# A change to a kernel

A Trainium2 kernel in Tile. Each change is traced through the code before it is run; then its result is given, and at the end why.

## The inputs

From the reference program:

~~~python
D_MODEL = 1024
BATCH = 1
SEQ = 4096
DEPTH = 1
D_MIX = D_MODEL
NORM_EPS = 1e-6
GLA_HEADS = 4
GLA_DK = 64
GLA_DV = 128
GLA_KW = GLA_HEADS * GLA_DK
GLA_VW = GLA_HEADS * GLA_DV
GLA_GATE_RANK = 16
GLA_TAU = 16.0
GLA_CHUNK = 64
RWKV_HEAD = 64
RWKV_W = D_MIX - GLA_VW
RWKV_HEADS = RWKV_W // RWKV_HEAD
RWKV_DECAY_RANK = 64
RWKV_A_RANK = 64
RWKV_GN_EPS = 64e-5
GLA_SPLITS = (GLA_KW, GLA_KW, GLA_VW, GLA_GATE_RANK, GLA_VW)
RWKV_SHIFT_SPLITS = (RWKV_W, RWKV_W, RWKV_W, RWKV_DECAY_RANK, RWKV_A_RANK)
GLA_IN = sum(GLA_SPLITS)
RWKV_SHIFT_W = sum(RWKV_SHIFT_SPLITS)
RWKV_IN = RWKV_SHIFT_W + RWKV_W
IN_WIDTH = GLA_IN + RWKV_IN
kernel_name = "hymba_gla_rwkv7_hybrid"
_drawn_inputs = setup_inputs
def setup_inputs(seed: int = 0) -> dict:
    key = jax.random.key(seed)
    ks = jax.random.split(key, 20)
    n = jax.random.normal
    L = DEPTH
    return {
        "x": n(ks[0], (BATCH, SEQ, D_MODEL), jnp.float32),
        "norm_w": 1.0 + 0.05 * n(ks[1], (L, D_MODEL), jnp.float32),
        "w_in": n(ks[2], (L, D_MODEL, IN_WIDTH), jnp.float32) * D_MODEL ** -0.5,
        "gla_gate_up": n(ks[3], (L, GLA_GATE_RANK, GLA_KW), jnp.float32) * GLA_GATE_RANK ** -0.5,
        "gla_gate_bias": 0.1 * n(ks[4], (L, GLA_KW), jnp.float32),
        "gla_norm_w": 1.0 + 0.05 * n(ks[5], (L, GLA_DV), jnp.float32),
        "rwkv_mu": jax.random.uniform(ks[6], (L, RWKV_SHIFT_W), jnp.float32),
        "rwkv_w0": jax.random.uniform(ks[7], (L, RWKV_W), jnp.float32, -6.0, -1.0),
        "rwkv_w_up": 0.1 * n(ks[8], (L, RWKV_DECAY_RANK, RWKV_W), jnp.float32),
        "rwkv_a0": 0.1 * n(ks[9], (L, RWKV_W), jnp.float32),
        "rwkv_a_up": 0.1 * n(ks[10], (L, RWKV_A_RANK, RWKV_W), jnp.float32),
        "rwkv_k_k": 0.85 + 0.05 * n(ks[11], (L, RWKV_W), jnp.float32),
        "rwkv_k_a": 1.0 + 0.05 * n(ks[12], (L, RWKV_W), jnp.float32),
        "rwkv_r_k": 0.1 * n(ks[13], (L, RWKV_HEADS, RWKV_HEAD), jnp.float32),
        "rwkv_ln_w": 1.0 + 0.05 * n(ks[14], (L, RWKV_W), jnp.float32),
        "rwkv_ln_b": 0.02 * n(ks[15], (L, RWKV_W), jnp.float32),
        "w_out": n(ks[16], (L, D_MIX, D_MODEL), jnp.float32) * D_MIX ** -0.5,
        "final_norm_w": 1.0 + 0.05 * n(ks[17], (D_MODEL,), jnp.float32),
    }
def setup_inputs(seed=0):
    import zlib
    import numpy as np
    out = dict(_drawn_inputs(seed))
    spreads = {}
    factors = {'gla_gate_bias': 3.511,
     'gla_norm_w': 2.685,
     'rwkv_w_up': 4.182,
     'rwkv_a0': 4.006,
     'rwkv_k_k': 3.057,
     'rwkv_k_a': 2.926,
     'rwkv_ln_w': 3.357,
     'rwkv_ln_b': 7.878}
    for name, (base, spread) in spreads.items():
        noise = np.random.default_rng([zlib.crc32(name.encode()), seed]).standard_normal(out[name].shape)
        drawn = base * np.exp(spread * noise) if base else spread * noise
        out[name] = __import__('jax').numpy.asarray(drawn.astype(out[name].dtype))
    for name, factor in factors.items():
        out[name] = (out[name] * factor).astype(out[name].dtype)
    return out
~~~

## The kernel

This version passes the check below.

~~~python
import math
from contextlib import ExitStack
import concourse.bass as bass
import concourse.tile as tile
from concourse import bass_isa, mybir
from concourse.masks import make_identity
from concourse._compat import with_exitstack
F32 = mybir.dt.float32
F16 = mybir.dt.float16
I32 = mybir.dt.int32
U8 = mybir.dt.uint8
AF = mybir.ActivationFunctionType
ALU = mybir.AluOpType
AX = mybir.AxisListType
PSUM = bass.MemoryType.PSUM
DRAM = bass.MemoryType.DRAM
P = 128
DM = 1024
KT = 8
TB = 512
C = 64
NW = {"r": 4, "g": 3, "o": 2}
NSA = 1
NXR = 2
NEWTON = {"a": "a", "g": "a", "c": "c"}
NM = {"g": 5, "r": 5}
STEP = 4
LAG = 2.3
XL = 0.0
PB = {"inr": 1, "ing": 1, "ino": 1, "ch": 1, "y": 1, "ab": 2, "g": 1}
NC = TB // C
DECAY = math.exp(-0.5)
W_WA = 0
W_R, W_RK, W_RV, W_RG = 1, 5, 9, 13
W_Q, W_K, W_V, W_GG = 17, 19, 21, 25
NWT = 29
PK_MU = 0
PK_W0 = 13
PK_A0 = 17
PK_KK = 21
PK_KA = 25
PK_RK = 29
PK_LW = 33
PK_LB = 37
PK_GB = 41
PK_GN = 43
PK_NW = 44
PK_FN = 52
NPK = 60
CK_BONES = 0
CK_GONES = 32
CK_C64 = 64
CK_MC = 128
CK_MG = 256
CK_SM = 384
CK_GM = 896
NCK = 1408
@with_exitstack
def hymba_kernel(ctx, tc, xT, wt, wg, wo, wua, gup, pk, ck, out):
    nc = tc.nc
    nc.scalar.preload_act_table_set("exp_and_others")
    NT = out.shape[1]
    NB = NT // TB
    one = ctx.enter_context(tc.tile_pool(name="one", bufs=1))
    wp = ctx.enter_context(tc.tile_pool(name="wp", bufs=1))
    big = ctx.enter_context(tc.tile_pool(name="big", bufs=1))
    un = ctx.enter_context(tc.tile_pool(name="un", bufs=1))
    rt = ctx.enter_context(tc.tile_pool(name="rt", bufs=1))
    dr = ctx.enter_context(tc.tile_pool(name="dr", bufs=1, space=DRAM))
    psp = ctx.enter_context(tc.tile_pool(name="psp", bufs=1, space=PSUM))
    TABLES = ("pkt", "scl", "invs", "hinv", "mu_s", "omu_s", "carry", "wosc", "woinv", "gnh")
    now = [0.0]
    streams = []
    ready, used, busy = {}, {}, {}
    def parts(ap):
        if ap.tensor.name.rsplit("_", 1)[0] in TABLES:
            return []
        if ap.space == DRAM:
            return [(ap.tensor.name, 0)]
        a = ap.start_partition()
        return [(ap.tensor.name, h) for h in range(a // 64, (a + ap.shape[0] - 1) // 64 + 1)]
    def place(eng, t, d):
        q = busy.setdefault(eng, [])
        while q and q[0][1] < now[0] - 100:
            q.pop(0)
        i = 0
        for i, (a, e) in enumerate(q):
            if t + d <= a:
                break
            t = max(t, e)
        else:
            i = len(q)
        q.insert(i, (t, t + d))
        return t
    def account(eng, out, ins, d, lag):
        rdy = lambda k: (lambda r: r[0] - 0.1 if r[1] == eng and eng in "VSG" else r[0])(ready.get(k, (0.0, "")))
        t = max([0.0] + [rdy(k) for a in ins for k in parts(a)]
                + [used.get(k, 0.0) for k in parts(out)]
                + [rdy(k) for k in parts(out) if eng != "T"])
        if eng == "T":
            t = max(t, now[0])
            now[0] = t + d
        else:
            t = place(eng, t, d)
        for a in ins:
            for k in parts(a):
                used[k] = max(used.get(k, 0.0), t + d + 0.1)
        for k in parts(out):
            ready[k] = (t + d + lag, eng)
    RATE = {"V": (0.07, 1 / 960), "S": (0.2, 1 / 1400), "G": (0.07, 1.6 / 960)}
    class Engine:
        def __init__(self, name, eng):
            self.name, self.eng = name, eng
        def __getattr__(self, op):
            f = getattr(self.eng, op)
            def call(*a, **kw):
                aps = [x for x in list(a) + list(kw.values()) if isinstance(x, bass.AP)]
                if aps:
                    o, ins = aps[0], aps[1:]
                    n = max(math.prod(x.shape) // max(x.shape[0], 1) for x in aps)
                    if self.name == "T":
                        r = ins[-1] if op == "matmul" else ins[0]
                        n = math.prod(r.shape) // r.shape[0] if op == "matmul" else r.shape[0]
                        account("T", o, ins, n * (4 if r.dtype == F32 else 1) / 2400, 0.25)
                    elif self.name == "D":
                        b = math.prod(o.shape) * (2 if o.dtype == F16 else 4)
                        account("D", o, ins, max(0.06, b / 3.6e5), LAG)
                    else:
                        fix, per = RATE[self.name]
                        account(self.name, o, ins, fix + n * per, 0.2)
                return f(*a, **kw)
            return call
    def after(*what):
        t = 0.0
        for x in what:
            if isinstance(x, tuple):
                r = ring.get((x[0], F32))
                for i in range(x[1] if r else 0):
                    y = r[1][(r[0] + i) % len(r[1])]
                    t = max([t] + [used.get(k, 0.0) for k in parts(y)])
            else:
                t = max([t] + [ready.get(k, (0.0, ""))[0] for k in parts(x)])
        return t
    def spawn(gen, prio):
        streams.append([prio, 0.0, None, gen])
    def run():
        while streams:
            can = [s for s in streams if s[2] is None or s[2]()]
            go = [s for s in can if s[1] <= now[0]]
            if not go:
                now[0] = min(s[1] for s in can)
                continue
            s = min(go, key=lambda s: s[0])
            try:
                y = next(s[3])
            except StopIteration:
                streams.remove(s)
                continue
            s[1], s[2] = (now[0], y) if callable(y) else (y, None)
    V, S, G, T, D = (Engine(n, e) for n, e in (("V", nc.vector), ("S", nc.scalar), ("G", nc.gpsimd), ("T", nc.tensor), ("D", nc.sync)))
    ring = {}
    def sb(pool, shape, dt, tag, bufs=1):
        key = (tag, dt)
        if key not in ring:
            ring[key] = [0, [pool.tile(shape, dt, tag=f"{tag}_{i}", name=f"{tag}_{i}") for i in range(bufs)]]
        r = ring[key]
        t = r[1][r[0] % len(r[1])]
        r[0] += 1
        return t
    def tmp():
        return sb(rt, [P, TB], F32, "xr", NXR)
    f4 = lambda t: t.rearrange("p (c t) -> p c t", c=4)
    f3 = lambda t: t.rearrange("p (c t) -> p c t", c=NC)
    xp = [[sb(big, [P, 2, 2, TB], F16, f"x16_{i}_{k}") for k in range(KT // 2)] for i in range(2)]
    x16 = [[x[k // 2][:, k % 2] for k in range(KT)] for x in xp]
    mfree = {k: [sb(big, [P, TB], F32, f"mg{k}{i}") for i in range(n)] for k, n in NM.items()}
    xfirst = (mfree["g"] + mfree["r"])[:KT]
    wot = lambda: sb(wp, [P, 2, KT, P], F16, "wo", NW["o"])
    for k in range(KT):
        D.dma_start(xfirst[k], xT[P * k:P * k + P, 0:TB])
    pkt = sb(one, [P, NPK], F32, "pkt")
    D.dma_start(pkt, pk)
    mc = sb(one, [P, 4, P], U8, "mc")
    mg = sb(one, [P, 4, P], U8, "mg")
    bones = sb(one, [P, 32], F32, "bones")
    gones = sb(one, [P, 32], F32, "gones")
    c64 = sb(one, [P, 64], F32, "c64")
    smask = sb(one, [P, TB], U8, "smask")
    gmask = sb(one, [P, TB], U8, "gmask")
    D.dma_start(bones, ck[:, CK_BONES:CK_BONES + 32])
    D.dma_start(gones, ck[:, CK_GONES:CK_GONES + 32])
    D.dma_start(c64, ck[:, CK_C64:CK_C64 + 64])
    ident = sb(one, [P, P], F32, "ident")
    make_identity(nc, ident)
    wuat = sb(one, [P, 512], F32, "wuat")
    D.dma_start(wuat, wua)
    gupt = sb(one, [P, 256], F32, "gupt")
    G.memset(gupt, 0.0)
    for g in range(4):
        D.dma_start(gupt[32 * g:32 * g + 16, :], gup)
    half_p = sb(one, [P, 12], F32, "half_p")
    V.tensor_scalar_mul(half_p, pkt[:, PK_W0:PK_W0 + 12], 0.5)
    hka = sb(one, [P, 8], F32, "hka")
    V.tensor_scalar_mul(hka[:, 0:4], pkt[:, PK_KA:PK_KA + 4], 0.5)
    V.tensor_scalar(hka[:, 4:8], pkt[:, PK_KA:PK_KA + 4], -0.5, 1.0, ALU.mult, ALU.add)
    omu = sb(one, [P, 13], F32, "omu")
    V.tensor_scalar(omu, pkt[:, PK_MU:PK_MU + 13], -1.0, 1.0, ALU.mult, ALU.add)
    mu_s = sb(one, [P, 13], F32, "mu_s")
    omu_s = sb(one, [P, 13], F32, "omu_s")
    invs = sb(one, [P, 32], F32, "invs")
    hinv = sb(one, [P, 32], F32, "hinv")
    carry = sb(one, [P, 13], F32, "carry")
    V.memset(carry, 0.0)
    gnh = sb(one, [P, 4], F32, "gnh")
    Sst = [sb(one, [P, 64], F32, f"Sst{p}") for p in range(4)]
    Gst = [sb(one, [P, P], F32, f"Gst{j}") for j in range(2)]
    for t in Sst + Gst:
        G.memset(t, 0.0)
    NBUF = 2
    De = [sb(un, [P, NC, P], F32, f"De{i}") for i in range(NBUF)]
    Do = [sb(un, [P, NC, P], F32, f"Do{i}") for i in range(NBUF)]
    Nb = [sb(un, [P, NC, P], F32, f"Nb{i}") for i in range(NBUF)]
    TT = [sb(un, [P, NC, 64], F32, f"TT{i}") for i in range(NBUF)]
    SC = [sb(un, [P, 4, P], F32, f"SC{i}") for i in range(1)]
    for i in range(NBUF):
        G.memset(De[i], 0.0)
        V.memset(Do[i], 0.0)
        G.memset(Nb[i], 0.0)
        V.memset(TT[i], 0.0)
    G.memset(SC[0], 0.0)
    def pow2(mx, s_out, i_out):
        b = sb(rt, [P, 4], F32, "pw", 4)
        V.tensor_scalar_max(b[:, 0:1], mx, 1e-30)
        V.tensor_scalar(b[:, 1:2].bitcast(I32), b[:, 0:1].bitcast(I32), 0x7F800000, None, ALU.bitwise_and)
        V.tensor_scalar(s_out.bitcast(I32), b[:, 1:2].bitcast(I32), -1.0, float(268 << 23), ALU.mult, ALU.add)
        V.tensor_scalar(i_out.bitcast(I32), b[:, 1:2].bitcast(I32), float(-(14 << 23)), None, ALU.add)
    def absmax_scale(src, s_out, i_out):
        m = sb(rt, [P, 2], F32, "am", 4)
        V.tensor_reduce(m[:, 0:1], src, op=ALU.max, axis=AX.XY if len(src.shape) == 3 else AX.X, apply_absolute_value=True)
        G.partition_all_reduce(m[:, 1:2], m[:, 0:1], P, bass_isa.ReduceOp.absmax)
        pow2(m[:, 1:2], s_out, i_out)
    raws = [xp[1][i].rearrange("p k a t -> p (k a t)").bitcast(F32).rearrange("p (k t) -> p k t", k=KT) for i in range(4)]
    hls = [wot(), wot()]
    wdr = [dr.tile([2, P, KT, P], F16, tag=f"wdr{i}", name=f"wdr{i}") for i in range(NWT + KT)]
    wgs = sb(one, [P, 2, KT, 32], F16, "wgs")
    scl = sb(one, [P, 40], F32, "scl")
    wosc = sb(one, [P, KT], F32, "wosc")
    woinv = sb(one, [P, KT], F32, "woinv")
    nwx = sb(one, [P, 10], F32, "nwx")
    split_done = set()
    def split(src, sc, h, l):
        S.activation(h, src, AF.Copy, scale=sc)
        V.scalar_tensor_tensor(l, src, sc, h, ALU.mult, ALU.subtract)
    def get_w(i, st="g"):
        if i not in split_done:
            yield lambda: i in split_done
        if st == "o":
            if done["W"] < NWT + KT:
                yield lambda: done["W"] == NWT + KT
            w = wot()
            w = [w[:, 0], w[:, 1]]
        else:
            w = [sb(wp, [P, KT, P], F16, "w" + st, NW[st]) for _ in range(2)]
        for a in range(2):
            D.dma_start(w[a], wdr[i][a])
        return w
    def load_raw(n, i):
        D.dma_start(raws[n % 4], wt[i] if i < NWT else wo[i - NWT])
    def split_w(n, i):
        raw, hl = raws[n % 4], hls[n % 2]
        if i >= NWT:
            k = i - NWT
            absmax_scale(raw, wosc[:, k:k + 1], woinv[:, k:k + 1])
            split(raw, wosc[:, k:k + 1], hl[:, 0], hl[:, 1])
        else:
            iv = invs[:, i:i + 1]
            absmax_scale(raw, scl[:, i:i + 1], iv)
            split(raw, scl[:, i:i + 1], hl[:, 0], hl[:, 1])
            V.tensor_scalar(iv, iv, nwx[:, 9:10], 0.125 if W_Q <= i < W_K else 1.0, ALU.mult, ALU.mult)
            if W_R <= i < W_RG or i == W_WA:
                j = i - 1 if i else 12
                V.tensor_tensor(mu_s[:, j:j + 1], pkt[:, j:j + 1], iv, ALU.mult)
                V.tensor_tensor(omu_s[:, j:j + 1], omu[:, j:j + 1], iv, ALU.mult)
            elif i >= W_GG or W_RG <= i < W_Q:
                V.tensor_scalar_mul(hinv[:, i:i + 1], iv, 0.5)
                if i >= W_GG:
                    h = i - W_GG
                    V.tensor_tensor(gnh[:, h:h + 1], hinv[:, i:i + 1], pkt[:, PK_GN:PK_GN + 1], ALU.mult)
        D.dma_start(wdr[i].rearrange("a p k t -> p a (k t)"), hl.rearrange("p a k t -> p a (k t)"))
        split_done.add(i)
        done["W"] += 1
    def w_order():
        a = [W_WA] + [w + p for p in range(4) for w in (W_RK, W_R, W_RV, W_RG)]
        g = [x for j in range(2) for x in (W_K + j, W_Q + j, W_V + 2 * j, W_V + 2 * j + 1, W_GG + 2 * j, W_GG + 2 * j + 1)]
        o = []
        while a or g:
            o += a[:3] + g[:2]
            a, g = a[3:], g[2:]
        return o + [NWT + n for n in range(KT)]
    def newton(src, mul, add, mx, st):
        v = sb(rt, [P, P], F32, "nv" + NEWTON[st])
        y = sb(rt, [P, P], F32, "ny" + st)
        t = sb(rt, [P, P], F32, "nt" + NEWTON[st])
        if mx is not None:
            V.tensor_scalar_max(v, src, mx)
        else:
            V.tensor_scalar(v, src, mul, add, ALU.mult, ALU.add)
        V.tensor_scalar(t.bitcast(I32), v.bitcast(I32), 1, None, ALU.logical_shift_right)
        V.tensor_scalar(y.bitcast(I32), t.bitcast(I32), -1.0, float(0x5F1FFFF9), ALU.mult, ALU.add)
        for a, c in ((-0.703952253, 1.681913948), (-0.5, 1.5000003)):
            V.tensor_tensor(t, y, y, ALU.mult)
            V.scalar_tensor_tensor(t, t, a, v, ALU.mult, ALU.mult)
            V.scalar_tensor_tensor(y, t, c, y, ALU.add, ALU.mult)
        return y
    def stat_mm(ps, ones, src):
        for g in range(4):
            T.matmul(ps[32 * g:32 * g + 32, 0:P], lhsT=ones, rhs=src[:, P * g:P * g + P], start=True, stop=True)
    def bcast(rows, heads, o, st):
        d = sb(dr, [heads, 4, P], F32, "bcd" + st, 2)
        if heads == 2:
            D.dma_start(d.rearrange("h g t -> g h t"), rows[0:P:16])
        else:
            D.dma_start(d[0], rows[0:P:32])
        n = P // heads
        D.dma_start(o, d.rearrange("h g t -> h (g t)").unsqueeze(1).broadcast_to((heads, n, TB)))
    def pbank(tag):
        return sb(psp, [P, TB], F32, tag, PB[tag])
    def x_block(b):
        acc = sb(rt, [P, TB], F32, "xacc")
        for k in range(KT):
            xr = sb(rt, [P, TB], F32, "xr", NXR)
            if b > 0:
                D.dma_start(xr, xT[P * k:P * k + P, TB * b:TB * b + TB])
            x = xr if b > 0 else xfirst[k]
            if k == 0:
                S.activation(acc, x, AF.Square)
            else:
                S.activation(xr, x, AF.Square)
                (G if b > 0 else V).tensor_tensor(acc, acc, xr, ALU.add)
        yield after(acc, ("ino", 1))
        ps = pbank("ino")
        stat_mm(ps, gones, acc)
        y = newton(ps[:, 0:P], 1.0 / DM, 1e-6, None, "g")
        rb = sb(rt, [P, TB], F32, "xacc")
        bcast(y, 1, rb, "x")
        xs = x16[b % 2]
        for k in range(KT):
            if b > 0:
                t = sb(rt, [P, TB], F32, "xr", NXR)
                D.dma_start(t, xT[P * k:P * k + P, TB * b:TB * b + TB])
            else:
                t = xfirst[k]
            V.scalar_tensor_tensor(t, t, nwx[:, k:k + 1], rb, ALU.mult, ALU.mult)
            S.copy(xs[k][:, 0, :], t)
            V.tensor_tensor(xs[k][:, 1, :], t, xs[k][:, 0, :], ALU.subtract)
        done["X0"] += 1
        yield now[0]
    def proj(w, xs, st="g"):
        yield after(w[0], xs[STEP - 1], ("in" + st, 1))
        ps = pbank("in" + st)
        for n, (a, c) in enumerate(((0, 0), (0, 1), (1, 0))):
            for k in range(KT):
                if k % STEP == 0 and n + k > 0:
                    yield after(w[a], xs[k + STEP - 1])
                T.matmul(ps, lhsT=w[a][:, k, :], rhs=xs[k][:, c, :], start=(n == 0 and k == 0), stop=(n == 2 and k == KT - 1))
        return ps
    def shift(ps, j, o):
        a = sb(rt, [P, TB + 1], F32, "sa", NSA)
        S.copy(a[:, 0:1], carry[:, j:j + 1])
        S.activation(a[:, 1:TB + 1], ps, AF.Copy, scale=mu_s[:, j:j + 1])
        V.scalar_tensor_tensor(o, ps, omu_s[:, j:j + 1], a[:, 0:TB], ALU.mult, ALU.add)
        S.copy(carry[:, j:j + 1], a[:, TB:TB + 1])
        return o
    lo, hi = slice(0, 64), slice(64, 128)
    def rwkv_ab(u, p, b, xs, WA):
        de, do, nb, tt = De[u % NBUF], Do[u % NBUF], Nb[u % NBUF], TT[u % NBUF]
        cs_ = slice(P * p, P * p + P)
        tA = lambda tag, n=1: sb(rt, [P, TB], F32, tag, n)
        rk = shift((yield from proj((yield from get_w(W_RK + p, "r")), xs, "r")), 4 + p, tA("rk"))
        rn = tA("rn")
        S.activation(rn, rk, AF.Square, scale=pkt[:, PK_KK + p:PK_KK + p + 1])
        yield after(("ab", 1))
        pz = pbank("ab")
        T.matmul(pz, lhsT=wuat[0:64, cs_], rhs=WA[0:64, :], start=True, stop=True)
        E = tA("E")
        S.activation(E, pz, AF.Tanh, scale=0.5, bias=half_p[:, p:p + 1])
        G.tensor_scalar(E, E, 0.5, 0.5, ALU.mult, ALU.add)
        V.tensor_tensor_scan(E, smask, E, 0.0, ALU.mult, ALU.add)
        EP = sb(rt, [P, NC, C + 1], F32, "EP", 1)
        G.memset(EP[:, :, 0:1], 1.0)
        S.activation(EP[:, :, 1:C + 1], f3(E), AF.Exp, scale=-DECAY)
        S.activation(E, E, AF.Exp, scale=DECAY)
        EM = f3(E)
        PC = sb(rt, [P, NC, 1], F32, "PC", 3)
        V.tensor_copy(PC, EP[:, :, C:C + 1])
        yield after(("ab", 1))
        pa = pbank("ab")
        T.matmul(pa, lhsT=wuat[64:128, cs_], rhs=WA[64:128, :], start=True, stop=True)
        ta = tA("ta")
        S.activation(ta, pa, AF.Tanh, scale=0.5, bias=half_p[:, 4 + p:5 + p])
        kf = tA("kf")
        G.tensor_scalar(kf, ta, hka[:, p:p + 1], hka[:, 4 + p:5 + p], ALU.mult, ALU.add)
        V.tensor_tensor(kf, kf, rk, ALU.mult)
        yield after(rn, ("ab", 1))
        pst = pbank("ab")
        stat_mm(pst, bones, rn)
        bcast(newton(pst[:, 0:P], None, None, 1e-24, "a"), 2, rn, "a")
        V.scalar_tensor_tensor(rn, rk, pkt[:, PK_KK + p:PK_KK + p + 1], rn, ALU.mult, ALU.mult)
        V.scalar_tensor_tensor(ta, ta, 1.0, rn, ALU.add, ALU.mult)
        r = shift((yield from proj((yield from get_w(W_R + p, "r")), xs, "r")), p, tA("r"))
        bk = sb(un, [P, NC, P], F32, "bk", 2)
        yield lambda: done["C"] >= u - 1
        for q_, d_ in ((lo, de), (hi, do)):
            V.tensor_tensor(d_[q_, :, 64:128], f3(r)[q_], EP[q_, :, 1:C + 1], ALU.mult)
        for q_, ob, ok in ((lo, lo, hi), (hi, hi, lo)):
            V.tensor_tensor(bk[q_, :, ok], f3(kf)[q_], EM[q_], ALU.mult)
        V.scalar_tensor_tensor(r, r, pkt[:, PK_RK + p:PK_RK + p + 1], kf, ALU.mult, ALU.mult)
        for q_, d_ in ((lo, de), (hi, do)):
            V.tensor_tensor(d_[q_, :, 0:64], f3(rn)[q_], EP[q_, :, 0:C], ALU.mult)
        for q_, ob, ok in ((lo, lo, hi), (hi, hi, lo)):
            V.scalar_tensor_tensor(bk[q_, :, ob], f3(ta)[q_], -0.5, EM[q_], ALU.mult, ALU.mult)
        v = shift((yield from proj((yield from get_w(W_RV + p, "r")), xs, "r")), 8 + p, tA("v"))
        yield after(r, ("ab", 1))
        pst = pbank("ab")
        stat_mm(pst, bones, r)
        brow = sb(rt, [P, P], F32, "brow", 1)
        S.copy(brow, pst[:, 0:P])
        bv = tA("bv", 2)
        bcast(brow, 2, bv, "b")
        V.tensor_tensor(bv, bv, v, ALU.mult)
        yield after(bk, de, do, ("ab", 2))
        for c0 in range(0, NC, 4):
            pe = f4(pbank("ab"))
            po = f4(pbank("ab"))
            for i in range(4):
                T.matmul(pe[:, i, :], lhsT=bk[0:64, c0 + i, :], rhs=de[0:64, c0 + i, :], start=True, stop=True)
                T.matmul(po[:, i, :], lhsT=bk[64:128, c0 + i, :], rhs=do[64:128, c0 + i, :], start=True, stop=True)
            cc = slice(c0, c0 + 4)
            V.copy_predicated(nb[0:64, cc, :], mc[0:64], pe[0:64])
            V.copy_predicated(nb[64:128, cc, :], mc[64:128], po[64:128])
            V.copy_predicated(de[64:128, cc, :], mc[64:128], pe[64:128])
            V.copy_predicated(do[0:64, cc, :], mc[0:64], po[0:64])
            yield after(("ab", 2))
        F = sb(rt, [P, 1024], F32, "f4", 1).rearrange("p (k t) -> p k t", k=32)
        nd = sb(dr, [4, NC, 32, 32], F32, "nd", 2)
        for q in range(4):
            h = 32 * (q % 2)
            D.dma_start(nd[q].rearrange("c j i -> j c i"), nb[32 * q:32 * q + 32, :, h:h + 32])
        D.dma_start(F, nd.rearrange("q c j i -> (q c) (j i)").unsqueeze(0).broadcast_to((4, 32, 1024)))
        Tc = sb(rt, [P, 8, 32], F32, "Tc", 1)
        tm = sb(rt, [P, 8, 32], F32, "tm", 1)
        G.memset(Tc, 0.0)
        for g in range(4):
            G.memset(Tc[32 * g:32 * g + 32].rearrange("p m i -> p (m i)")[:, g:256:36], 1.0)
        for j in range(31):
            m, w = j // 4 + 1, 31 - j
            G.tensor_tensor(tm[:, :m, :w], Tc[:, :m, j:j + 1].broadcast_to((P, m, w)),
                            F[:, j:j + 1, j + 1:].broadcast_to((P, m, w)), ALU.mult)
            G.tensor_tensor(Tc[:, :m, j + 1:], Tc[:, :m, j + 1:], tm[:, :m, :w], ALU.add)
        td = sb(dr, [8, 4, 32, 32], F32, "td", 2)
        for g in range(4):
            D.dma_start(td[:, g].rearrange("m q i -> q m i"), Tc[32 * g:32 * g + 32])
        for q in range(4):
            h = 32 * (q % 2)
            D.dma_start(tt[32 * q:32 * q + 32, :, h:h + 32],
                              td[:, :, NC * q:NC * q + NC].rearrange("m g c i -> (m g) c i"))
        for c0 in range(0, NC, 4):
            yield after(("ab", 1))
            pt = f4(pbank("ab"))
            for i in range(4):
                T.transpose(pt[:, i, :], bk[:, c0 + i, :], ident)
            S.copy(bk[:, c0:c0 + 4, :], pt)
        yield after(v, ("ab", 1))
        sv = sb(un, [P, NC, 2, 64], F32, "sv", 2)
        pv = pbank("ab").rearrange("p (c t) -> p c t", c=NC)
        for c in range(NC):
            t_ = slice(C * c, C * c + C)
            T.matmul(pv[64:128, c, :], lhsT=v[0:64, t_], rhs=c64[0:64, :], start=True, stop=True)
            T.matmul(pv[0:64, c, :], lhsT=v[64:128, t_], rhs=c64[64:128, :], start=True, stop=True)
        S.copy(sv[64:128, :, 0, :], pv[64:128])
        S.copy(sv[0:64, :, 1, :], pv[0:64])
        i = W_RG + p
        pg = yield from proj((yield from get_w(i, "r")), xs, "r")
        tg = tA("rgs", 2)
        S.activation(tg, pg, AF.Tanh, scale=hinv[:, i:i + 1])
        V.scalar_tensor_tensor(tg, tg, 1.0, pg, ALU.add, ALU.mult)
        units[u] = (de, do, nb, tt, sv, bk, PC, bv, tg)
        done["A"] += 1
    def rwkv_c(p, b, mgt, st_):
        de, do, nb, tt, sv, bkt, PC, bv, tg = st_
        Ta = sb(rt, [P, NC, 32], F32, "Ta", 1)
        Vs = sb(rt, [P, NC, 32], F32, "Vs", 1)
        yield after(tt, nb)
        for q0 in (0, 64):
            V.transpose(Ta[q0:q0 + 32], tt[q0:q0 + 32, :, 0:32])
        yield after(Ta, ("y", 1))
        pl = pbank("y").rearrange("p (a c t) -> p a c t", a=2, c=NC)
        for c in range(NC):
            for q0 in (0, 64):
                T.matmul(pl[q0 + 32:q0 + 64, 0, c, :], lhsT=nb[q0:q0 + 32, c, 32:64], rhs=Ta[q0:q0 + 32, c, :],
                         start=True, stop=True)
        for q0 in (0, 64):
            V.tensor_copy(Vs[q0 + 32:q0 + 64], pl[q0 + 32:q0 + 64, 0])
        yield after(Vs)
        for c in range(NC):
            for q0 in (0, 64):
                T.matmul(pl[q0:q0 + 32, 1, c, :], lhsT=Vs[q0 + 32:q0 + 64, c, :], rhs=tt[q0 + 32:q0 + 64, c, 32:64],
                         start=True, stop=True)
        for q0 in (0, 64):
            S.copy(tt[q0:q0 + 32, :, 32:64], pl[q0:q0 + 32, 1])
        yield after(tt, bkt, sv, ("y", 1))
        py = pbank("y").rearrange("p (c t) -> p c t", c=NC)
        st = Sst[p]
        S.copy(sv[0:64, 0, 0, :], st[0:64])
        V.tensor_copy(sv[64:128, 0, 1, :], st[64:128])
        dd = ((lo, de, 0), (hi, do, 1))
        for c in range(NC):
            pc = pbank("ch").rearrange("p (a t) -> p a t", a=8)
            for q_, d_, e in dd:
                T.matmul(pc[q_, 0, :], lhsT=d_[:, c, 0:64], rhs=sv[:, c, e, :], start=True, stop=True)
            us = sb(rt, [P, 64], F32, "us", 2)
            S.copy(us, pc[:, 0, :])
            for q_, d_, e in dd:
                T.matmul(py[q_, c, :], lhsT=sv[:, c, e, :], rhs=d_[:, c, 64:128], start=True, stop=False)
            psd = sb(rt, [P, 64], F32, "psd", 2)
            for q_, d_, e in dd:
                S.activation(psd[q_], sv[q_, c, e, :], AF.Copy, scale=PC[q_, c])
            yield after(us) + XL
            for q_, d_, e in dd:
                T.matmul(pc[q_, 1, :], lhsT=tt[q_, c, :], rhs=us[q_], start=True, stop=True)
            S.copy(sv[lo, c, 0, :], pc[lo, 1, :])
            S.copy(sv[hi, c, 1, :], pc[hi, 1, :])
            yield after(sv) + XL
            for q_, d_, e in dd:
                T.matmul(pc[q_, 2, :], lhsT=bkt[:, c, q_], rhs=sv[:, c, e, :], start=True, stop=True)
            for q_, d_, e in dd:
                T.matmul(py[q_, c, :], lhsT=sv[q_, c, e, :], rhs=nb[q_, c, 64:128], start=False, stop=True)
            for q_, d_, e in dd:
                dst = sv[q_, c + 1, e, :] if c < NC - 1 else st[q_]
                V.scalar_tensor_tensor(dst, pc[q_, 2, :], PC[q_, c], psd[q_], ALU.mult, ALU.add)
            yield after(sv, ("ch", 1)) + XL
        y = sb(rt, [P, TB], F32, "cy")
        rs = sb(rt, [P, TB], F32, "crs")
        S.copy(y, py.rearrange("p c t -> p (c t)"))
        S.activation(rs, y, AF.Square)
        yield after(rs, ("ch", 1))
        pst = pbank("ch")
        stat_mm(pst, bones, rs)
        bcast(newton(pst[:, 0:P], 1.0 / 64, 64e-5, None, "c"), 2, rs, "c")
        V.tensor_tensor(y, y, rs, ALU.mult)
        V.scalar_tensor_tensor(y, y, pkt[:, PK_LW + p:PK_LW + p + 1], bv, ALU.mult, ALU.add)
        i = W_RG + p
        G.tensor_scalar(y, y, pkt[:, PK_LB + p:PK_LB + p + 1], hinv[:, i:i + 1], ALU.add, ALU.mult)
        yield lambda: len(mfree["r"]) > 0
        mgt[4 + p] = mfree["r"].pop(0)
        V.tensor_tensor(mgt[4 + p], y, tg, ALU.mult)
        absmax(mgt, 4 + p)
        done["C"] += 1
    def gla_lr(xs):
        yield after(wgs, xs[KT - 1], ("g", 1))
        pr = pbank("g")
        for n, (a, c) in enumerate(((0, 0), (0, 1), (1, 0))):
            for k in range(2):
                for g in range(4):
                    T.matmul(pr[32 * g:32 * g + 32, :], lhsT=wgs[:, a, 2 * g + k, :], rhs=xs[2 * g + k][:, c, :],
                             start=(n == 0 and k == 0), stop=(n == 2 and k == 1))
                yield now[0]
        glr = sb(rt, [P, TB], F32, "glr")
        S.activation(glr, pr, AF.Copy, scale=invs[:, NWT:NWT + 1])
        return glr
    gla = {}
    def gla_proj(j, b, xs):
        n = 2 * b + j
        tG = lambda tag, n=1: sb(rt, [P, TB], F32, tag, n)
        g = gla[n] = {}
        i = W_K + j
        pkk = yield from proj((yield from get_w(i)), xs)
        yield lambda: done["GE"] > n
        ki = g["ki"] = f4(tG("ki"))
        V.scalar_tensor_tensor(ki, f4(pkk), invs[:, i:i + 1], g["bc"], ALU.mult, ALU.mult)
        i = W_Q + j
        pq = yield from proj((yield from get_w(i)), xs)
        qi = g["qi"] = f4(tG("qi"))
        V.scalar_tensor_tensor(qi, f4(pq), invs[:, i:i + 1], g["ep"], ALU.mult, ALU.mult)
        vt = g["vt"] = sb(un, [P, 4, 2 * P], F32, "vt", 1)
        for m in range(2):
            i = W_V + 2 * j + m
            w = yield from get_w(i)
            yield after(w[0], w[1], ("ing", 1))
            ps = f4(pbank("ing"))
            for t in range(4):
                for m_, (a, c) in enumerate(((0, 0), (0, 1), (1, 0))):
                    for k in range(KT):
                        T.matmul(ps[:, t, :], lhsT=xs[k][:, c, P * t:P * t + P], rhs=w[a][:, k, :],
                                 start=(m_ == 0 and k == 0), stop=(m_ == 2 and k == KT - 1))
                    if t < 3 or m_ < 2:
                        yield now[0]
            S.activation(vt[:, :, P * m:P * m + P], ps, AF.Copy, scale=invs[:, i:i + 1])
        done["GV"] += 1
        for e in range(2):
            i = W_GG + 2 * j + e
            pg = yield from proj((yield from get_w(i)), xs)
            yield lambda: done["GH"] >= 2 * n + e - 1
            tg = g[e] = tG("gg", 2)
            S.activation(tg, pg, AF.Tanh, scale=hinv[:, i:i + 1])
            V.scalar_tensor_tensor(tg, tg, 1.0, pg, ALU.add, ALU.mult)
            done["GG"] += 1
    def gla_pair(j, b, mgt, glr):
        n = 2 * b + j
        tG = lambda tag, n=1: sb(rt, [P, TB], F32, tag, n)
        gb = pkt[:, PK_GB + j:PK_GB + j + 1]
        yield after(glr, ("g", 1))
        pz = pbank("g")
        T.matmul(pz, lhsT=gupt[:, P * j:P * j + P], rhs=glr, start=True, stop=True)
        bc, ep = tG("gbc"), tG("gep")
        V.tensor_scalar(bc, pz, gb, 0.0, ALU.add, ALU.min)
        S.activation(ep, pz, AF.Abs, bias=gb)
        S.activation(ep, ep, AF.Exp, scale=-1.0)
        S.activation(ep, ep, AF.Ln, bias=1.0)
        G.tensor_tensor(bc, bc, ep, ALU.subtract)
        V.tensor_tensor_scan(bc, gmask, bc, 0.0, ALU.mult, ALU.add)
        bc, ep = f4(bc), f4(ep)
        nm = sb(rt, [P, 4, 4], F32, "nm", 2)
        mid = bc[:, :, 63:64].rearrange("p c o -> p (c o)")
        G.tensor_scalar(nm[:, 0], mid, -1.0 / 16, None, ALU.mult)
        G.tensor_scalar(nm[:, 1], mid, 1.0 / 16, None, ALU.mult)
        S.activation(nm[:, 2], mid, AF.Exp, scale=1.0 / 16)
        for c in range(4):
            S.activation(ep[:, c], bc[:, c], AF.Exp, scale=1.0 / 16, bias=nm[:, 0, c:c + 1])
            S.activation(bc[:, c], bc[:, c], AF.Exp, scale=-1.0 / 16, bias=nm[:, 1, c:c + 1])
        V.tensor_copy(nm[:, 3], ep[:, :, P - 1:P].rearrange("p c o -> p (c o)"))
        V.tensor_tensor(nm[:, 2, 1:4], nm[:, 2, 1:4], nm[:, 3, 0:3], ALU.mult)
        yield lambda: n in gla
        g = gla[n]
        g["bc"], g["ep"] = bc, ep
        done["GE"] += 1
        yield lambda: done["GV"] > n
        ki, qi, vt = g["ki"], g["qi"], g["vt"]
        kt, sm = bc, ep
        yield after(ki, ("g", 1))
        pt = f4(pbank("g"))
        for c in range(4):
            T.transpose(pt[:, c, :], ki[:, c, :], ident)
        S.copy(kt, pt)
        yield after(kt, vt, ("g", 1))
        pd = f4(pbank("g"))
        for c in range(4):
            for e in range(2):
                q_ = slice(64 * e, 64 * e + 64)
                T.matmul(pd[q_, c, :], lhsT=kt[:, c, q_], rhs=vt[:, c, P * e:P * e + P], start=True, stop=True)
        gs = Gst[j]
        t = gs
        for c in range(4):
            S.activation(sm[:, c], t, AF.Copy, scale=nm[:, 2, c:c + 1])
            o = sb(rt, [P, P], F32, "gt", 2)
            V.scalar_tensor_tensor(o, t, nm[:, 2, c:c + 1], pd[:, c, :], ALU.mult, ALU.add)
            t = o
        S.activation(gs, t, AF.Copy, scale=nm[:, 3, 3:4])
        for e in range(2):
            h = 2 * j + e
            q_ = slice(64 * e, 64 * e + 64)
            yield after(qi, ki, ("g", 1))
            sc = SC[0]
            pp = f4(pbank("g"))
            for c in range(4):
                T.matmul(pp[:, c, :], lhsT=ki[q_, c, :], rhs=qi[q_, c, :], start=True, stop=True)
            V.copy_predicated(sc, mg, pp)
            yield after(sc, sm, vt, ("g", 1))
            po = f4(pbank("g"))
            for c in range(4):
                T.matmul(po[:, c, :], lhsT=vt[:, c, P * e:P * e + P], rhs=sc[:, c, :], start=True, stop=False)
                T.matmul(po[:, c, :], lhsT=sm[q_, c, :], rhs=qi[q_, c, :], start=False, stop=True)
            o, rs = tG("go"), tG("grs")
            S.copy(o, po.rearrange("p c t -> p (c t)"))
            S.activation(rs, o, AF.Square)
            yield after(rs, ("g", 1))
            pst = pbank("g")
            stat_mm(pst, gones, rs)
            bcast(newton(pst[:, 0:P], 1.0 / P, 1e-6, None, "g"), 1, rs, "g")
            V.scalar_tensor_tensor(o, o, gnh[:, h:h + 1], rs, ALU.mult, ALU.mult)
            yield lambda: len(mfree["g"]) > 0 and done["GG"] > 2 * n + e
            mgt[h] = mfree["g"].pop(0)
            V.tensor_tensor(mgt[h], o, g[e], ALU.mult)
            absmax(mgt, h)
            done["GH"] += 1
        gla.pop(n)
    def absmax(mgt, k):
        V.tensor_reduce(mgt[KT][:, k:k + 1], mgt[k], op=ALU.max, axis=AX.X, apply_absolute_value=True)
    def out_block(b, mgt):
        am = sb(rt, [P, 4], F32, "oam", 2)
        absmax_scale(mgt[KT], am[:, 0:1], am[:, 1:2])
        mh = x16[b % 2]
        for k in range(KT):
            S.activation(mh[k][:, 0, :], mgt[k], AF.Copy, scale=am[:, 0:1])
            V.scalar_tensor_tensor(mh[k][:, 1, :], mgt[k], am[:, 0:1], mh[k][:, 0, :], ALU.mult, ALU.subtract)
        acc = sb(rt, [P, TB], F32, "xacc")
        for n in range(KT):
            w = yield from get_w(NWT + n, "o")
            ps = yield from proj(w, mh, "o")
            iv = sb(rt, [P, 1], F32, "iv", 4)
            V.tensor_tensor(iv, am[:, 1:2], woinv[:, n:n + 1], ALU.mult)
            xr = sb(rt, [P, TB], F32, "xr", NXR)
            D.dma_start(xr, xT[P * n:P * n + P, TB * b:TB * b + TB])
            V.scalar_tensor_tensor(mgt[n], ps, iv, xr, ALU.mult, ALU.add)
            if n == 0:
                S.activation(acc, mgt[n], AF.Square)
            else:
                S.activation(xr, mgt[n], AF.Square)
                G.tensor_tensor(acc, acc, xr, ALU.add)
        yield after(acc, ("ino", 1))
        pst = pbank("ino")
        stat_mm(pst, gones, acc)
        rs = sb(rt, [P, TB], F32, "xacc")
        bcast(newton(pst[:, 0:P], 1.0 / DM, 1e-6, None, "g"), 1, rs, "g")
        for n in range(KT):
            V.scalar_tensor_tensor(mgt[n], mgt[n], pkt[:, PK_FN + n:PK_FN + n + 1], rs, ALU.mult, ALU.mult)
            D.dma_start(out[P * n:P * n + P, TB * b:TB * b + TB], mgt[n])
            mfree["g" if n < 4 else "r"].append(mgt[n])
        yield now[0]
    done = dict.fromkeys(("A", "C", "G", "GE", "GV", "GG", "GH", "O", "X", "X0", "W"), 0)
    absmax_scale(pkt[:, PK_NW:PK_NW + KT], nwx[:, 8:9], nwx[:, 9:10])
    V.tensor_scalar(nwx[:, 0:KT], pkt[:, PK_NW:PK_NW + KT], nwx[:, 8:9], 1.0 / 32, ALU.mult, ALU.mult)
    V.tensor_scalar_mul(nwx[:, 9:10], nwx[:, 9:10], 32.0)
    raw = sb(rt, [P, 1024], F32, "f4", 1).rearrange("p (k t) -> p k t", k=KT)[:, :, 0:16]
    D.dma_start(raw, wg)
    iv = invs[:, NWT:NWT + 1]
    absmax_scale(raw, scl[:, NWT:NWT + 1], iv)
    V.tensor_tensor(iv, iv, nwx[:, 9:10], ALU.mult)
    G.memset(wgs, 0.0)
    split(raw, scl[:, NWT:NWT + 1], wgs[:, 0, :, 0:16], wgs[:, 1, :, 0:16])
    units = {}
    mgts = [[None] * KT + [sb(one, [P, KT], F32, f"mxs{b % 3}")] for b in range(NB)]
    def masks():
        for m_, o_ in ((smask, CK_SM), (gmask, CK_GM)):
            mt = tmp()
            D.dma_start(mt, ck[:, o_:o_ + TB])
            V.tensor_copy(m_, mt)
        mtmp = tmp().rearrange("p (a i) -> p a i", a=4)[:, 0:2]
        D.dma_start(mtmp, ck[:, CK_MC:CK_MC + 256].rearrange("p (m i) -> p m i", m=2))
        for i in range(4):
            V.tensor_copy(mc[:, i, :], mtmp[:, 0, :])
            V.tensor_copy(mg[:, i, :], mtmp[:, 1, :])
    def stream_w():
        o = w_order()
        for n in range(4):
            load_raw(n, o[n])
        yield lambda: done["X0"] > 0
        masks()
        for n, i in enumerate(o):
            split_w(n, i)
            if n + 4 < len(o):
                load_raw(n + 4, o[n + 4])
            yield after(hls[n % 2])
    def stream_x():
        for b in range(NB):
            yield lambda: done["O"] >= b - 1 and (b == 0 or done["A"] > 4 * b - 4 and done["W"] == NWT + KT)
            yield from x_block(b)
            done["X"] += 1
    def stream_a():
        for b in range(NB):
            yield lambda: done["X"] > b
            xs = x16[b % 2]
            WA = shift((yield from proj((yield from get_w(W_WA, "r")), xs, "r")), 12, sb(rt, [P, TB], F32, "wa"))
            S.activation(WA[0:64, :], WA[0:64, :], AF.Tanh)
            for p in range(4):
                yield from rwkv_ab(4 * b + p, p, b, xs, WA)
    def stream_c():
        for u in range(4 * NB):
            yield lambda: done["A"] > u
            yield from rwkv_c(u % 4, u // 4, mgts[u // 4], units.pop(u))
    def stream_p():
        for b in range(NB):
            yield lambda: done["X"] > b
            for j in range(2):
                yield lambda: done["GH"] >= 4 * b + 2 * j
                yield from gla_proj(j, b, x16[b % 2])
    def stream_g():
        for b in range(NB):
            yield lambda: done["X"] > b
            glr = yield from gla_lr(x16[b % 2])
            for j in range(2):
                yield from gla_pair(j, b, mgts[b], glr)
            done["G"] += 1
    def stream_o():
        for b in range(NB):
            yield lambda: done["C"] >= 4 * b + 4 and done["G"] > b and done["X"] >= min(b + 2, NB)
            yield from out_block(b, mgts[b])
            done["O"] += 1
    with tc.manual_schedule(engines={mybir.EngineType.PE}):
        for prio, gen in enumerate((stream_c(), stream_g(), stream_a(), stream_x(), stream_o(), stream_p(), stream_w())):
            spawn(gen, prio)
        run()
def _layout(d):
    import numpy as np
    f = lambda n: np.asarray(d[n])[0]
    x = np.asarray(d["x"])[0]
    w = f("w_in")
    RW = 1552
    cols = [np.r_[RW + 1536:RW + 1664]]
    for o in (RW, RW + 512, RW + 1024, RW + 1664):
        cols += [np.arange(o + P * p, o + P * p + P) for p in range(4)]
    for o, n in ((0, 2), (256, 2), (512, 4), (1040, 4)):
        cols += [np.arange(o + P * p, o + P * p + P) for p in range(n)]
    kp = lambda a: np.ascontiguousarray(a.reshape(KT, P, a.shape[1]).transpose(1, 0, 2))
    wt = np.stack([kp(w[:, c]) for c in cols])
    wg = kp(w[:, 1024:1040])
    wo = np.stack([kp(f("w_out")[:, P * n:P * n + P]) for n in range(KT)])
    wua = np.concatenate([f("rwkv_w_up"), f("rwkv_a_up")], 0)
    col = lambda a: np.asarray(a).reshape(-1, P).T
    mu = f("rwkv_mu")
    pk = np.concatenate([col(mu[:1536]), col(mu[1536:]), col(f("rwkv_w0")), col(f("rwkv_a0")), col(f("rwkv_k_k")),
                         col(f("rwkv_k_a")), col(f("rwkv_r_k")), col(f("rwkv_ln_w")), col(f("rwkv_ln_b")),
                         col(f("gla_gate_bias")), col(f("gla_norm_w")), col(f("norm_w")),
                         col(d["final_norm_w"])], 1)
    i = np.arange(P)
    ck = np.zeros((P, NCK), np.float32)
    ck[:64, CK_BONES] = 1
    ck[64:, CK_BONES + 16] = 1
    ck[:, CK_GONES] = 1
    ck[:, CK_C64:CK_C64 + 64] = np.tile(np.eye(64) - 1.0 / 64, (2, 1))
    j, t = i[:, None] % 64, np.arange(64)[None]
    ck[:, CK_MC:CK_MC + 64] = t > j
    ck[:, CK_MC + 64:CK_MC + 128] = t >= j
    ck[:, CK_MG:CK_MG + 128] = i[None] >= i[:, None]
    ck[:, CK_SM:CK_SM + TB] = np.arange(TB) % C != 0
    ck[:, CK_GM:CK_GM + TB] = np.arange(TB) % P != 0
    return {"xT": x.T, "wt": wt, "wg": wg, "wo": wo, "wua": wua, "gup": f("gla_gate_up"), "pk": pk, "ck": ck}
def kernel(**inputs):
    import numpy as _np
    import concourse.bacc as _bacc
    import concourse.tile as _tile
    from concourse import mybir as _mybir
    from concourse.bass_utils import run_bass_kernel_spmd as _run
    nc = _bacc.Bacc("TRN2", target_bir_lowering=False, num_devices=1)
    arrays, args = {}, []
    for name, a in _layout(inputs).items():
        a = _np.ascontiguousarray(a)
        arrays[f"in_{name}_dram"] = a
        args.append(nc.dram_tensor(f"in_{name}_dram", a.shape, _mybir.dt.from_np(a.dtype), kind="ExternalInput").ap())
    nt = inputs["x"].shape[1]
    args.append(nc.dram_tensor("out_0_dram", (DM, nt), F32, kind="ExternalOutput").ap())
    with _tile.TileContext(nc, schedule_with_timeline_sim=True) as tc:
        hymba_kernel(tc, *args)
    r = _run(nc, [arrays], core_ids=[0])
    got = r.results[0]["out_0_dram"]
    return _np.ascontiguousarray(got.T)[None]
~~~

## The check

Each version is built for the chip and then run in the instruction-level simulator with its race detector on. The run must end, and the outputs must be finite and agree with the reference within bounds. A version can fail by a data race, a semaphore race, a deadlock, NaN or inf, wrong values, a read of memory that it has not written, or a refusal by the build. The simulator fills memory that was never written with NaN and refuses most reads of bytes that still belong to an earlier tile. Tile gives a tile its slot at its first write; tiles of one tag take their slots in the order in which the code first writes them, while other ready work may be reordered; a deadlock over slots is found when the kernel is built.

## Change 1, to the kernel above

~~~diff
--- before.py
+++ after.py
@@ -27,6 +27,7 @@
 STEP = 4
 LAG = 2.3
 XL = 0.0
+PACE = 6.0
 PB = {"inr": 1, "ing": 1, "ino": 1, "ch": 1, "y": 1, "ab": 2, "g": 1}
 NC = TB // C
 DECAY = math.exp(-0.5)
@@ -312,9 +313,9 @@
             V.scalar_tensor_tensor(t, t, a, v, ALU.mult, ALU.mult)
             V.scalar_tensor_tensor(y, t, c, y, ALU.add, ALU.mult)
         return y
-    def stat_mm(ps, ones, src):
+    def stat_mm(ps, ones, src, first=True, last=True):
         for g in range(4):
-            T.matmul(ps[32 * g:32 * g + 32, 0:P], lhsT=ones, rhs=src[:, P * g:P * g + P], start=True, stop=True)
+            T.matmul(ps[32 * g:32 * g + 32, 0:P], lhsT=ones, rhs=src[:, P * g:P * g + P], start=first, stop=last)
     def bcast(rows, heads, o, st):
         d = sb(dr, [heads, 4, P], F32, "bcd" + st, 2)
         if heads == 2:
@@ -327,19 +328,25 @@
         return sb(psp, [P, TB], F32, tag, PB[tag])
     def x_block(b):
         acc = sb(rt, [P, TB], F32, "xacc")
+        if b == 0:
+            ps = pbank("ino")
         for k in range(KT):
             xr = sb(rt, [P, TB], F32, "xr", NXR)
             if b > 0:
                 D.dma_start(xr, xT[P * k:P * k + P, TB * b:TB * b + TB])
             x = xr if b > 0 else xfirst[k]
-            if k == 0:
+            if b == 0:
+                S.activation(xr, x, AF.Square)
+                stat_mm(ps, gones, xr, k == 0, k == KT - 1)
+            elif k == 0:
                 S.activation(acc, x, AF.Square)
             else:
                 S.activation(xr, x, AF.Square)
-                (G if b > 0 else V).tensor_tensor(acc, acc, xr, ALU.add)
-        yield after(acc, ("ino", 1))
-        ps = pbank("ino")
-        stat_mm(ps, gones, acc)
+                G.tensor_tensor(acc, acc, xr, ALU.add)
+        if b > 0:
+            yield after(acc, ("ino", 1))
+            ps = pbank("ino")
+            stat_mm(ps, gones, acc)
         y = newton(ps[:, 0:P], 1.0 / DM, 1e-6, None, "g")
         rb = sb(rt, [P, TB], F32, "xacc")
         bcast(y, 1, rb, "x")
@@ -452,11 +459,12 @@
         G.memset(Tc, 0.0)
         for g in range(4):
             G.memset(Tc[32 * g:32 * g + 32].rearrange("p m i -> p (m i)")[:, g:256:36], 1.0)
+        E = V if u == 4 * NB - 1 else G
         for j in range(31):
             m, w = j // 4 + 1, 31 - j
-            G.tensor_tensor(tm[:, :m, :w], Tc[:, :m, j:j + 1].broadcast_to((P, m, w)),
+            E.tensor_tensor(tm[:, :m, :w], Tc[:, :m, j:j + 1].broadcast_to((P, m, w)),
                             F[:, j:j + 1, j + 1:].broadcast_to((P, m, w)), ALU.mult)
-            G.tensor_tensor(Tc[:, :m, j + 1:], Tc[:, :m, j + 1:], tm[:, :m, :w], ALU.add)
+            E.tensor_tensor(Tc[:, :m, j + 1:], Tc[:, :m, j + 1:], tm[:, :m, :w], ALU.add)
         td = sb(dr, [8, 4, 32, 32], F32, "td", 2)
         for g in range(4):
             D.dma_start(td[:, g].rearrange("m q i -> q m i"), Tc[32 * g:32 * g + 32])
@@ -677,8 +685,8 @@
             pst = pbank("g")
             stat_mm(pst, gones, rs)
             bcast(newton(pst[:, 0:P], 1.0 / P, 1e-6, None, "g"), 1, rs, "g")
+            yield lambda: len(mfree["g"]) > 0 and done["GG"] > 2 * n + e
             V.scalar_tensor_tensor(o, o, gnh[:, h:h + 1], rs, ALU.mult, ALU.mult)
-            yield lambda: len(mfree["g"]) > 0 and done["GG"] > 2 * n + e
             mgt[h] = mfree["g"].pop(0)
             V.tensor_tensor(mgt[h], o, g[e], ALU.mult)
             absmax(mgt, h)
@@ -750,7 +758,7 @@
             split_w(n, i)
             if n + 4 < len(o):
                 load_raw(n + 4, o[n + 4])
-            yield after(hls[n % 2])
+            yield max(after(hls[n % 2]), PACE * n)
     def stream_x():
         for b in range(NB):
             yield lambda: done["O"] >= b - 1 and (b == 0 or done["A"] > 4 * b - 4 and done["W"] == NWT + KT)
~~~

### Trace

1. Hunks in order.
- `PACE = 6.0`: new constant, used only in `stream_w`.
- `stat_mm`: gains `first`, `last`, passed as `start`, `stop`; defaults True.
- `x_block`: for b == 0 the bank `ino` is taken before the loop, each square goes to the `xr` ring (tags `xr_0`, `xr_1`), and 8 x 4 matmuls accumulate into `ps[:, 0:128]`. `acc` (tag `xacc_0`) is no longer written for b == 0. For b > 0 the add stays on G.
- `rwkv_ab`: name `E` rebound; the 31-step loop on `Tc`, `tm`, `F` runs on V for u == 4*NB-1.
- `gla_pair`: the read of `gnh[:, h]` moves below the wait on `mfree["g"]` and `done["GG"]`.
- `stream_w`: yields the larger of `after(hls[n % 2])` and `6.0 * n`; alters emission order of the streams.

2. `stat_mm` other callers pass three arguments, so they keep start=True, stop=True. Nothing changes there.

3. Accumulation in `ino`, b == 0. Does one group's start wipe another's partial sum? Group g writes `ps[32g:32g+32, 0:128]`, with `gones` of shape [128, 32], so M = 32, exactly quadrant g. The Trainium skill, PSUM — Partial Sum Buffer, states that a first matmul clears the written-bits of the bank only on the quadrants it writes, and that groups in different quadrants of one bank are independent; its warning concerns two groups in one quadrant. Trip k = 0: four matmuls with start=True, quadrants 0 to 3, each overwrites. Trip k = 3: start=False, stop=False, each adds onto its own quadrant. Trip k = 7: start=False, stop=True. All four use K = 128 from partition 0, so they differ in column tile only, not row tile. The loop has no yield, so no other stream emits a matmul into `ino` between k = 0 and k = 7. One group per quadrant closes the suspicion.

4. Value of the sum. Column 0 of `gones` is 1, the rest 0. Row 32g ends with the sum over k and over partitions of x squared for tokens 128g to 128g+127, the same total as the sum over `acc`; only the fp32 order differs. Rows 32g+1 to 32g+31 hold 0, are written, and give v = 1e-6 in `newton`, finite. `bcast(y, 1, ...)` reads `rows[0:P:32]`.

5. The `xr` ring for b == 0. k = 0 now writes `xr_0` (`S.activation(xr, x, AF.Square)`), k = 1 `xr_1`, k = 2 `xr_0`, k = 7 `xr_1`. The ring counter advanced eight times before the change too, so later users get the same tiles. Each tile is written by S before T reads it as fp32 rhs in SBUF, legal with fp32 `gones`. The overwrite at k+2 follows the T read of the same tile object, a write-after-read that Tile tracks. Can the fixed PE order deadlock? The matmuls of trip k wait on the square of trip k; that square waits on the DMA of `xfirst[k]` and the matmuls of trip k-2, all emitted earlier. These are the first PE matmuls of the streams, since `stream_w` waits on `done["X0"] > 0` and the others on `done["X"]`, `stream_c` through `done["A"]`. No cycle forms.

6. `acc` unwritten for b == 0. `sb` with one buffer returns the same object `xacc_0` for `acc` and `rb`. Is it read before a write? For b == 0 `acc` is no longer read; the first write is the DMA in `bcast(y, 1, rb, "x")`, covering [128, 512], ahead of `V.scalar_tensor_tensor(t, t, nwx[:, k:k + 1], rb, ...)`. The removed `yield after(acc, ("ino", 1))` was an emission delay, not a semaphore. With it gone `x_block(0)` is emitted in one piece, before `masks()` takes `xr` through `tmp()`.

7. Rebinding `E`. Is the tile `E` used after the new line? Its last uses are `S.activation(E, E, AF.Exp, ...)` and `EM = f3(E)`; later code reads `EM` only, and each call reassigns `E = tA("E")`. Closed by `EM`.

8. V for u = 31 (NB = 4096/512 = 8). Operands `Tc`, `tm`, `F` are fp32 SBUF, all starting at partition 0, so both inputs start in one quadrant. j = 0: m = 1, w = 31, `tm[:, :1, :31]`. j = 15: m = 4, w = 16. j = 30: m = 8, w = 1, `Tc[:, :8, 31:]`, inside [128, 8, 32]. Broadcast steps lie on free dims, two of them at most. The second op is in place with identical in and out patterns. `Tc` is written by `G.memset(Tc, 0.0)`, `F` by its DMA, `tm` by the first op over the same slice read by the second. The G-to-V and V-to-V dependencies are on tile objects that Tile orders; the `td` DMAs read `Tc` after V's last write.

9. Moved read of `gnh[:, h]`. Who writes it? `split_w` for i = W_GG + h. `done["GG"] > 2n + e` is raised in `gla_proj` only after `get_w(W_GG + 2j + e)` passed `i in split_done`. For n = 0, e = 0, h = 0 the write is thus emitted before the read. Before the move only `done["GV"]` stood in front of it; with slower splitting this line is what keeps the read behind its write. Do `o` and `rs` survive the yield? Tags `go`, `grs` appear only in `gla_pair`, one stream. The `bcast` DMA from `nyg` was emitted before the yield. Can the wait block? `gla_proj` needs `done["GH"] >= 2n + e - 1`, already met from the previous head.

10. Pacing: other weight-derived tables. The order starts 0, 5, 1, 19, 17, 9, 13, 6, 21, 22. `mu_s[:, 12]`, `mu_s[:, 4+p]`, `mu_s[:, p]`, `mu_s[:, 8+p]` are read in `shift` after `get_w` of tile j+1 (or 0). `invs[:, i]` and `hinv[:, i]` in `gla_proj` and `rwkv_ab` follow `get_w(i)`. `hinv` in `rwkv_c` follows `done["A"] > u`. `woinv` follows `get_w(NWT + n, "o")`. Masks are emitted by `masks()` before any split; `smask` use follows `get_w(W_WA)`. `gmask` in `gla_pair` does not wait on a split: is it emitted before `masks()`? After `done["X0"]` rises, `x_block` yields, `stream_x` (priority 3) resumes and raises `done["X"]`. `gla_lr` then yields `after(wgs, xs[7], ...)`, a future time since `now` has advanced only by 32 matmuls, so `stream_w` is the ready stream and emits `masks()` first. `now` is about 32 x 0.21 = 7, while `xs[7]` sits behind eight squares, `newton` and two DMAs of lag 2.3; the gap holds.

11. Pacing: aliases. `raws` alias `xp[1]`; `x_block(1)` waits on `done["W"] == NWT + KT`. `hls` share the `wo` ring; `get_w(.., "o")` waits on the same count. `xfirst` aliases `mfree` tiles, popped only after `x_block(0)`. Python scheduler: `stream_w` yields a number, so `can` is never empty while it lives, and `now[0] = min(...)` reaches 6n; last n = 36 gives 216. Shared `newton` buffers are written and consumed without a yield between. Each tag holds one persistent tile, so a new order raises no slot wait; no tile is added.

12. Weighing. No fault was followed to a failure. The riskiest new access is the interleaved accumulation into `ino`, closed by `ps[32 * g:32 * g + 32, 0:P]`, one quadrant per group with `k == 0` as start. Next comes the `gnh` read under the new pacing, closed by `done["GG"] > 2 * n + e`. Residual risk lies in the emission order of step 10. The version is expected to pass.

Verdict before the run: it passes the check (chance of passing: 85 in 100).

### Result

The version passed the check.

## Why change 1 passed

A near version read memory that it had not written, or went out of bounds:

~~~text
RuntimeError: Attempt to read data for sbuf tensor gnh_0_140 (id: 43) accessed memory that's uninitialized
~~~

From that version to this one:

~~~diff
--- before.py
+++ after.py
@@ -460,9 +460,10 @@
         for g in range(4):
             G.memset(Tc[32 * g:32 * g + 32].rearrange("p m i -> p (m i)")[:, g:256:36], 1.0)
+        E = V if u == 4 * NB - 1 else G
         for j in range(31):
             m, w = j // 4 + 1, 31 - j
-            G.tensor_tensor(tm[:, :m, :w], Tc[:, :m, j:j + 1].broadcast_to((P, m, w)),
+            E.tensor_tensor(tm[:, :m, :w], Tc[:, :m, j:j + 1].broadcast_to((P, m, w)),
                             F[:, j:j + 1, j + 1:].broadcast_to((P, m, w)), ALU.mult)
-            G.tensor_tensor(Tc[:, :m, j + 1:], Tc[:, :m, j + 1:], tm[:, :m, :w], ALU.add)
+            E.tensor_tensor(Tc[:, :m, j + 1:], Tc[:, :m, j + 1:], tm[:, :m, :w], ALU.add)
         td = sb(dr, [8, 4, 32, 32], F32, "td", 2)
         for g in range(4):
@@ -685,6 +686,6 @@
             stat_mm(pst, gones, rs)
             bcast(newton(pst[:, 0:P], 1.0 / P, 1e-6, None, "g"), 1, rs, "g")
+            yield lambda: len(mfree["g"]) > 0 and done["GG"] > 2 * n + e
             V.scalar_tensor_tensor(o, o, gnh[:, h:h + 1], rs, ALU.mult, ALU.mult)
-            yield lambda: len(mfree["g"]) > 0 and done["GG"] > 2 * n + e
             mgt[h] = mfree["g"].pop(0)
             V.tensor_tensor(mgt[h], o, g[e], ALU.mult)
~~~

The weakest place was the read of `gnh[:, h:h + 1]` in `gla_pair`. Its only writer is `split_w`, for i = W_GG + h. Tile draws dependencies from the accesses traced so far, so a read emitted before its writer is not held behind it; the rule comes from the code: emission order must put the split first.

In the original kernel the read stood after `done["GV"] > n`, which covers the `W_K`, `W_Q` and `W_V` tiles of the pair but no `W_GG` tile. In `w_order`, tiles 21 and 22 are at positions 8 and 9, while tile 25 is at position 13. No `after` call names `gnh` either, so `after` never delays on it. Only the unpaced speed of `stream_w` likely protected the read there. With `PACE * n`, the split at position 13 is emitted no earlier than 6.0 x 12 = 72 on the emission clock.

The near version kept the read above the yield and got "Attempt to read data for sbuf tensor gnh_0_140 ... uninitialized". The message names the tensor, not the instruction, but `gnh` has one reader. This version moves `V.scalar_tensor_tensor(o, o, gnh[:, h:h + 1], rs, ...)` below `done["GG"] > 2 * n + e`, which `gla_proj` raises only after `get_w(W_GG + 2 * j + e)` found `i in split_done`.

On a chip. No chip run of this version is shown, and a pass in the simulator leaves that open.

The trace in hindsight. The forecast was right. Step 9 decided it: it tied the `gnh` read to `split_w` through `done["GG"]`, and the near version's message confirms that risk. Step 12 ranked it second, behind `ino`. In step 10 the product "32 x 0.21 = 7" holds: each `stat_mm` matmul has an rhs of 128 columns, so d = 128 x 4 / 2400 = 0.21 and the product is 6.8. The step is false in saying that `now` "has advanced only by 32 matmuls", since `account` lifts each T start to the ready time of `xr`, behind the `xfirst` DMA and the squares. The conclusion of the step still holds: `xs[7]` depends on those matmuls through `newton` and `bcast`, so its ready time lies after `now`, and `masks()` is emitted first.

To carry over. When a change delays the stream that fills small tables, list every table that stream writes and check that each reader is emitted behind a wait tied to that entry's own write, not merely behind an earlier stage.
